# A change to a kernel

A Trainium2 kernel in raw Bass. Each change is traced through the code before it is run; then its result is given, and at the end why.

## The inputs

From the reference program:

~~~python
D_MODEL = 1024
BATCH = 1
SEQ = 1024
DEPTH = 2
DEC_BATCH = 8
DEC_SEQ = 8
PAST_LEN = 8192
PAGE_SIZE = 128
N_AB_LAYERS = (DEPTH + 1) // 2
N_CD_LAYERS = DEPTH // 2
D_A = D_MODEL // 2
CONV_A = 3
N_HEADS_B = 8
NOPE_DIM = 64
ROPE_DIM = 32
V_DIM = 64
Q_RANK = 384
KV_RANK = 256
ROPE_THETA = 10000.0
Q_BLOCK = 128
D_C = D_MODEL // 2
CONV_C = 31
D_D = D_MODEL // 2
G_D = 8
CHUNK = 128
D_FF = ((8 * D_MODEL // 3 + 255) // 256) * 256
D_IN_AB = 3 * D_A + Q_RANK + KV_RANK + ROPE_DIM
D_MIX_AB = D_A + N_HEADS_B * V_DIM
D_IN_CD = 2 * D_C + 2 * D_D
D_MIX_CD = D_C + D_D
EPS = 1e-6
NEG_INF = -1e30
SCALE_B = (NOPE_DIM + ROPE_DIM) ** -0.5
kernel_name = 'hybrid_shortconv_mla_conformer_gmlp_step'
~~~

The reference program's inputs, by name, type and shape:

~~~text
x_prompt: float32 [1, 1024, 1024]
x_sample: float32 [8, 8, 1024]
cache_ckv: float32 [1, 640, 128, 256]
cache_kpe: float32 [1, 640, 128, 32]
state_conv_a: float32 [1, 8, 2, 512]
state_conv_c: float32 [1, 8, 30, 512]
page_table: int32 [8, 64]
c_prompt: float32 [1, 1024]
c_sample: float32 [8, 1024]
w_mod: float32 [2, 1024, 6144]
b_mod: float32 [2, 6144]
norm_mix_pre: float32 [2, 1024]
norm_mix_post: float32 [2, 1024]
norm_ffn_pre: float32 [2, 1024]
norm_ffn_post: float32 [2, 1024]
w_in_ab: float32 [1, 1024, 2208]
conv_a_w: float32 [1, 3, 512]
q_norm: float32 [1, 384]
w_q_up: float32 [1, 384, 768]
kv_norm: float32 [1, 256]
w_kv_up: float32 [1, 256, 1024]
w_out_ab: float32 [1, 1024, 1024]
w_in_cd: float32 [1, 1024, 2048]
conv_c_w: float32 [1, 31, 512]
conv_c_b: float32 [1, 512]
ln_c_g: float32 [1, 512]
ln_c_b: float32 [1, 512]
ln_v_g: float32 [1, 512]
ln_v_b: float32 [1, 512]
w_spatial: float32 [1, 8, 128, 128]
b_spatial: float32 [1, 8, 128]
w_out_cd: float32 [1, 1024, 1024]
w_ffn_gate: float32 [2, 1024, 2816]
w_ffn_up: float32 [2, 1024, 2816]
w_ffn_down: float32 [2, 2816, 1024]
~~~

## The kernel

This version passes the check below. Parts that the changes do not touch are left out, as marked.

~~~python
from contextlib import ExitStack
import numpy as np
import concourse.bass as bass
from concourse import mybir
ALU = mybir.AluOpType
ACT = mybir.ActivationFunctionType
AX = mybir.AxisListType
F32 = mybir.dt.float32
F32R = mybir.dt.float32r
I32 = mybir.dt.int32
ds = bass.ds
P = 128
D = 1024
KD = D // P
NPR = 1024
NB, NT = 8, 8
NSA = NB * NT
T = NPR + NSA
Q = T // 4
DA = 512
KA = DA // P
NH, NOPE, ROPE, VD = 8, 64, 32, 64
QR, KR = 384, 256
QH = NOPE + ROPE
PAGE, NPG, PAST = 128, 64, 8192
CONVA, CONVC = 3, 31
# ... lines 27 to 31 left out
DIN_AB = 3 * DA + QR + KR + ROPE
DIN_CD = 4 * DA
EPS = 1e-6
SCALE = float(QH) ** -0.5
# ... lines 36 to 47 left out
M_SHM, M_SCM, M_GM, M_SHF, M_SCF, M_GF = 0, 8, 16, 24, 32, 40
NM = 48
# ... lines 50 to 125 left out
def sum_quarters(pe, c, bank, sq, start, stop):
    for q in range(4):
        ins = pe.matmul(c.ps[32 * q:32 * q + 32, bank, 0:Q], c.ones[:, 0:32], sq[:, q * Q:(q + 1) * Q],
# ... lines 129 to 135 left out
class Stream:
# ... lines 137 to 167 left out
    def products(self, pe, u, turn, n, HS, m=P):
# ... lines 169 to 171 left out
def three_pass(pe, ps, bank, w, HS, K, col, m, k0=0, k1=None):
# ... lines 173 to 213 left out
def stage_tail(c, HS, l, w_out, spill, nxt, out, ring, split, w_ahead):
# ... lines 215 to 221 left out
    with Stage(nc) as cm:
# ... lines 223 to 247 left out
        sig_done, gated, hid_hi, hid_lo, y_set, f_squared, f_taken, turned, o_copied = sems(
            nc, cm, "sig_done", "gated", "hid_hi", "hid_lo", "y_set", "f_squared", "f_taken", "turned", "o_copied")
# ... lines 250 to 267 left out
        def qs(q):
            return slice(q * Q, (q + 1) * Q)
# ... lines 270 to 384 left out
        def _(pe):
# ... lines 386 to 394 left out
            def product(n, b, t, slot, q):
                free(n)
                pe.wait_ge(w_lo, t + 1)
                wt = slots[slot].rearrange("p a (k n) -> p a k n", k=KD)
                for k in range(KD):
                    for j, (a, e) in enumerate(((0, 0), (0, 1), (1, 0))):
                        ins = pe.matmul(bank(b), wt[:, a, k, :], HS[:, e, k, qs(q)], start=(k == 0 and j == 0),
                                        stop=(k == KD - 1 and j == 2))
                ins.then_inc(computed, 1)
# ... lines 404 to 410 left out
            def sum_y(q):
# ... lines 412 to 414 left out
                pe.matmul(c.ps[:, 6, 0:Q], c.ones[:, :], y_sum(q), start=True, stop=True).then_inc(y_summed, 1)
            def sum_x(p, q):
# ... lines 417 to 420 left out
                pe.matmul(c.ps[:, 7, 0:Q], c.ones[:, :], x_sum[:, 0:Q], start=True, stop=True).then_inc(x_summed, 1)
            def add_f(q, d):
# ... lines 423 to 425 left out
                pe.matmul(c.ps[:, 6, 0:Q], c.ones[:, :], sqa[d % 2][:, :], start=(d == 0), stop=(d == KD - 1)
                          ).then_inc(f_taken, 1)
            for q in range(4):
                for d in range(KD):
# ... lines 430 to 435 left out
                    product(U.mix(d, q), U.mix(d, q), d, d, q)
            for q in range(4):
                for t in range(4):
# ... lines 439 to 444 left out
                    product(U.first(t, q), U.first(t, q), KD + t, early_slot(KD + t), q)
            with pe.Fori(1, NGRP - 1) as i:
                for q in range(4):
                    product(U.gate(i, 0, q), U.gate(0, 0, q), group_tile(i, 0), 0, q)
# ... lines 449 to 453 left out
                for q in range(4):
                    product(U.up(i, 0, q), U.up(0, 0, q), group_tile(i, 3), 3, q)
                for q in range(4):
                    product(U.gate(i, 1, q), U.gate(0, 1, q), group_tile(i, 4), 4, q)
                for q in range(4):
                    product(U.up(i, 1, q), U.up(0, 1, q), group_tile(i, 5), 5, q)
            def final(q):
                for t, pos in enumerate((0, 3, 4, 5)):
                    product(U.final(t, q), U.final(t, q), group_tile(NGRP - 1, pos), pos, q)
# ... lines 463 to 513 left out
        def _(act):
            def to_hi(t, slot, u, turn, done):
                if done is not None:
                    act.wait_ge(computed, done)
                act.wait_ge(w_in[u], 16 * turn + 16)
                act.activation(slots[slot][:, 0, :], raw[u][:, :], ACT.Copy).then_inc(w_hi, 1)
            def early_hi(t):
                to_hi(t, early_slot(t), early_raw[t], early_turn[t], U.mix(early_slot(t), 3) + 1 if t >= KD else None)
            def empty(d, q):
# ... lines 523 to 533 left out
                act.activation(dst, bank(n), ACT.Square, scale=D ** -0.5).then_inc(y_squared, 1)
                g = c.mod[:, NM * l + M_GM + d, 0:1]
                if q < 3:
                    act.activation(Y[:, d, qs(q)], bank(n), ACT.Copy, scale=g).then_inc(freed_act, 1)
                else:
                    act.activation(Y[:, d, 3 * Q:NPR], bank(n)[:, 0:QP], ACT.Copy, scale=g)
                    act.activation(Y[:, d, NPR:T], bank(n)[:, QP:Q], ACT.Copy).then_inc(freed_act, 1)
            def square_x(p, q, i):
# ... lines 542 to 558 left out
                act.activation(two(dst), Y[:, 2 * i:2 * i + 2, qs(q)], ACT.Square, scale=D ** -0.5).then_inc(x_squared, 1)
            def root_y(p, q):
# ... lines 561 to 567 left out
                act.activation(rs[0][:, :], c.ps[:, 6, 0:Q], ACT.Sqrt, bias=c.eps[:, 0:1]).then_inc(y_root, 1)
            def root_x(p, q):
# ... lines 570 to 575 left out
                act.activation(rs[1][:, :], c.ps[:, 7, 0:Q], ACT.Sqrt, bias=c.eps[:, 0:1]).then_inc(x_root, 1)
            def high(q, k):
                n = Q if q < 3 else QP
                act.wait_ge(h_made, 8 * q + k + 1)
                act.activation(HS[:, 0, k, q * Q:q * Q + n], h_first[k % 2][:, 0:n], ACT.Identity,
                               bias=c.mod[:, NM * l + M_SHF + k, 0:1]).then_inc(h_hi, 1)
            def scaled_high(q, k):
# ... lines 583 to 586 left out
                t, bias, scale = h_next[k % 4][:, 0:n], c.mod[:, m + shift + k, 0:1], c.mod[:, m + part + k, 0:1]
                act.activation(HS[:, 0, k, q * Q:q * Q + n], t, ACT.Identity, bias=bias, scale=scale)
                act.activation(t, t, ACT.Identity, bias=bias, scale=scale).then_inc(h_hi, 1)
# ... lines 590 to 644 left out
            def to_hi_group(i, pos, done):
                to_hi(None, pos, pos % 2, i * 3 + (1 + pos // 2), done)
# ... lines 647 to 693 left out
            def square_f(q, d):
                n = 8 * q + d
                act.wait_ge(y_set, n + 1)
                if n >= 2:
                    act.wait_ge(f_taken, n - 1)
                act.activation(sqa[d % 2][:, :], Y[:, d, qs(q)], ACT.Square, scale=D ** -0.5).then_inc(f_squared, 1)
# ... lines 700 to 716 left out
            for f in range(2):
                to_hi(None, 1 + f, f, T_LAST // 2 - 2, U.SEAM)
# ... lines 719 to 732 left out
            def next_high(k):
                layer, part, shift = nxt
                act.wait_ge(h_made, 32 + 24 + k + 1)
                act.activation(HS[:, 0, k, 3 * Q:NPR], h_next[k % 4][:, 0:QP], ACT.Identity,
                               bias=c.mod[:, NM * layer + shift + k, 0:1]).then_inc(h_hi, 1)
# ... lines 738 to 763 left out
        def _(pool):
            def to_lo(t, slot, u):
                pool.wait_ge(w_hi, t + 1)
                pool.tensor_tensor(slots[slot][:, 1, :], raw[u][:, :], slots[slot][:, 0, :].bitcast(F32), ALU.subtract
                                   ).then_inc(w_lo, 1)
            def early_lo(t):
                to_lo(t, early_slot(t), early_raw[t])
# ... lines 771 to 818 left out
            with pool.Fori(1, NGRP) as i:
                for pos in range(6):
                    to_lo(group_tile(i, pos), pos, pos % 2)
            for f in range(2):
                to_lo(T_LAST + f, 1 + f, f)
# ... lines 824 to 839 left out
        def _(dve):
# ... lines 841 to 845 left out
            def gate_samples(p, part):
# ... lines 847 to 849 left out
                else:
                    dve.wait_ge(y_set, 32)
# ... lines 852 to 1020 left out
            def finish(d, q):
                n = U.close(d, q)
                dve.wait_ge(computed, n + 1)
                dve.tensor_tensor(Y[:, d, qs(q)], Y[:, d, qs(q)], bank(n), ALU.add).then_inc(y_set, 1)
                dve.wait_ge(y_set, 8 * q + d + 1)
# ... lines 1026 to 1128 left out
def stage_begin(c, X, spill, x_spilled):
    nc = c.nc
    with Stage(nc) as cm:
# ... lines 1132 to 1134 left out
        san = tile(nc, cm, "state_a_nat", [16, DA])
        scn = tile(nc, cm, "state_c_nat", [120, 2, DA])
# ... lines 1137 to 1199 left out
        def _(pool):
            pool.memset(c.ones[:, :], 1.0).then_inc(ones_set, 1)
            pool.memset(c.eps[:, :], EPS).then_inc(ones_set, 1)
# ... lines 1203 to 1208 left out
        def _(act):
# ... lines 1210 to 1215 left out
            for t in range(XT + 1):
# ... lines 1217 to 1221 left out
                act.activation(square[0:n, :], src, ACT.Square, scale=D ** -0.5, accum_out=r[0:n, t:t + 1]
# ... lines 1223 to 1225 left out
            act.activation(r[:, 0:XT], r[:, 0:XT], ACT.Sqrt, bias=c.eps[:, 0:1]).then_inc(rooted, 1)
            act.activation(r[0:NSA, XT:XT + 1], r[0:NSA, XT:XT + 1], ACT.Sqrt, bias=c.eps[0:NSA, 0:1]).then_inc(rooted, 1)
# ... lines 1228 to 1243 left out
        def _(pe):
# ... lines 1245 to 1286 left out
            for t in range(XT + 1):
                n = held(t)
                ins = pe.matmul(c.ps[:, t // 4, (t % 4) * P:(t % 4) * P + n], c.ones[0:n, :], c.x_scale[0:n, t * P:t * P + n],
# ... lines 1290 to 1350 left out
def front_column(t):
# ... lines 1352 to 1354 left out
    return {"cq": 3 * DA, "ckv": 3 * DA + QR, "go": 0, "gi": DA, "xa": 2 * DA}[kind] + s * P
def stage_front(c, HS, ya, cq, ckv, kq, tab, ctok, spill, x_spilled):
# ... lines 1357 to 1363 left out
    NTL = NPR // P + 1
# ... lines 1365 to 1372 left out
    token_at = {34 + 2 * t: t for t in range(NTL)}
# ... lines 1374 to 1377 left out
    with Stage(nc) as cm:
# ... lines 1379 to 1383 left out
        last = tile(nc, cm, "z_last", [P, KA, 18])
        last_t = tile(nc, cm, "z_last_t", [18, DA])
# ... lines 1386 to 1405 left out
        def qs(q):
            return slice(q * Q, (q + 1) * Q)
# ... lines 1408 to 1417 left out
        def _(sp):
# ... lines 1419 to 1430 left out
            def store_tokens(t):
                sp.wait_ge(tok_copied, 2 * t + 2)
                if t < NTL - 1:
# ... lines 1434 to 1461 left out
        def _(pe):
            def product(n):
                t, q = units[n]
                if n >= NBK:
                    wait_free(pe, n - NBK)
                if t >= 2:
                    pe.wait_ge(w_lo, t - 1)
                if n < 16:
                    pe.wait_ge(h_lo, 8 * (q + 1) + (1 if q == 3 else 0))
                wt = w[t % NSL][:, :, :].rearrange("p a (k n) -> p a k n", k=KD)
                for k in range(KD):
                    for j, (a, e) in enumerate(((0, 0), (0, 1), (1, 0))):
                        ins = pe.matmul(bank(n), wt[:, a, k, :], HS[:, e, k, qs(q)], start=(k == 0 and j == 0),
                                        stop=(k == KD - 1 and j == 2))
                ins.then_inc(computed, 1)
            def sum_squares(j):
# ... lines 1478 to 1484 left out
                pe.matmul(c.ps[:, 5, 0:Q], c.ones[:, :], ss[j // 4][:, qs(q)], start=True, stop=True).then_inc(summed, 1)
# ... lines 1486 to 1492 left out
            def turn_tokens(t):
                n = P if t < NTL - 1 else NSA
# ... lines 1495 to 1516 left out
            for n in range(N + 2):
# ... lines 1518 to 1527 left out
                if n < N:
                    product(n)
            pe.wait_ge(last_set, KA)
            pe.wait_ge(tok_copied, 2 * NTL)
            for k in range(KA):
                ins = pe.transpose(c.ps[0:18, 5, k * P:(k + 1) * P], last[:, k, :], c.ident)
            ins.then_inc(last_turned, 1)
        @block.scalar
        def _(act):
            def first_high(k):
                act.wait_ge(h_made, k + 1)
                act.activation(HS[:, 0, k, 0:Q], hr[k % 4], ACT.Identity, bias=c.mod[:, M_SHM + k, 0:1]).then_inc(h_hi, 1)
            def high(q, k):
                n = Q if q < 3 else QP
                act.wait_ge(h_made, 8 * q + k + 1)
                t, bias, scale = hr[k % 4][:, 0:n], c.mod[:, M_SHM + k, 0:1], c.mod[:, M_SCM + k, 0:1]
                act.activation(HS[:, 0, k, q * Q:q * Q + n], t, ACT.Identity, bias=bias, scale=scale)
                act.activation(t, t, ACT.Identity, bias=bias, scale=scale).then_inc(h_hi, 1)
            def to_hi(t):
                if t >= 4:
                    act.wait_ge(computed, hi_after[t] + 1)
                act.wait_ge(w_in[t % 2], 16 * (t // 2 - 1) + 16)
                act.activation(w[t % NSL][:, 0, :], raw[t % 2][:, :], ACT.Copy).then_inc(w_hi, 1)
            def empty(n):
# ... lines 1552 to 1554 left out
                if kind in ("cq", "ckv"):
# ... lines 1556 to 1565 left out
                    act.activation(dst, bank(n), ACT.Square, scale=width ** -0.5).then_inc(squared, 1)
# ... lines 1567 to 1578 left out
            def root(j):
                act.wait_ge(summed, j + 1)
                act.activation(ss[j // 4][:, qs(j % 4)], c.ps[:, 5, 0:Q], ACT.Sqrt, bias=c.eps[:, 0:1]).then_inc(rooted, 1)
# ... lines 1582 to 1586 left out
            def copy_tokens(t):
                n = P if t < NTL - 1 else NSA
# ... lines 1589 to 1591 left out
                dst = ct[t % 2][:, :] if t < NTL - 1 else ctok[:, :]
# ... lines 1593 to 1596 left out
            to_hi(2)
            to_hi(3)
            act.wait_ge(x_spilled, 16)
            for n in range(N + 2):
                if n in sum_at:
                    root(sum_at[n])
# ... lines 1603 to 1606 left out
                if n < N:
# ... lines 1608 to 1616 left out
                    for t in range(4, NFT):
                        if hi_after[t] == n:
                            to_hi(t)
        @block.gpsimd
        def _(pool):
# ... lines 1622 to 1626 left out
            def to_lo(t):
                pool.wait_ge(w_hi, t - 1)
                pool.tensor_tensor(w[t % NSL][:, 1, :], raw[t % 2][:, :], w[t % NSL][:, 0, :].bitcast(F32), ALU.subtract
                                   ).then_inc(w_lo, 1)
            def add(n):
                t, q = units[n]
                m = square_slot(n)
                pool.wait_ge(squared, sum(FRONT[u][0] in ("cq", "ckv") for u, _ in units[:n + 1]))
                if m >= 1:
                    pool.wait_ge(added, m)
                acc = ss[t == 4][:, qs(q)]
                pool.tensor_tensor(acc, acc, sq[m % 2], ALU.add).then_inc(added, 1)
            to_lo(2)
            to_lo(3)
            for n in range(N):
# ... lines 1642 to 1647 left out
                for t in range(4, NFT):
                    if hi_after[t] == n:
                        to_lo(t)
        @block.vector
        def _(dve):
# ... lines 1653 to 1698 left out
            def conv(j):
# ... lines 1700 to 1708 left out
                dve.tensor_copy(last[:, j, 0:2], z[:, NPR - 2:NPR])
                step(dve.tensor_copy(last[:, j, 2:18].rearrange("p (b k) -> p b k", k=2), zs[:, :, 8:10]))
# ... lines 1711 to 1774 left out
            dve.tensor_copy(last_t[:, :], c.ps[0:18, 5, 0:DA]).then_inc(last_out, 1)
def stage_attention(c, cq, ckv, kq, tab, yb, qlat, qpe):
    nc = c.nc
    NQ = NPR // P
    NU = NH * NQ
    NP2 = NU // 2
    with Stage(nc) as cm:
# ... lines 1782 to 1809 left out
        for u in range(NU):
# ... lines 1811 to 1820 left out
        def _(pe):
# ... lines 1822 to 1906 left out
            for u in range(NU + 2):
                if u + 2 < NU:
                    scores(u + 2)
                if 1 <= u <= NU:
# ... lines 1911 to 1914 left out
        def _(act):
# ... lines 1916 to 1926 left out
            def exp(u):
# ... lines 1928 to 1933 left out
                act.activation(pr[u % 3][:, 0:n], sc[u % 2][:, 0:n], ACT.Exp, bias=st[u % 4][:, 1:2], scale=SCALE,
# ... lines 1935 to 1946 left out
            for u in range(NU + 3):
                if u < NU:
                    exp(u)
                if 2 <= u < NU + 2:
# ... lines 1951 to 1954 left out
        def _(dve):
# ... lines 1956 to 1979 left out
            def maxes(u):
# ... lines 1981 to 1991 left out
                dve.tensor_scalar(s[:, 1:2], s[:, 0:1], -SCALE, None, ALU.mult).then_inc(biased, 1)
# ... lines 1993 to 2002 left out
            for u in range(NU):
                invert(u)
                if u + 2 < NU:
                    maxes(u + 2)
        @block.gpsimd
        def _(pool):
# ... lines 2009 to 2019 left out
            for u in range(NU):
# ... lines 2021 to 2024 left out
def stage_paged(c, ckv, kq, ctok, qlat, qpe, yb, ring, w_next):
# ... lines 2026 to 2031 left out
    with Stage(nc) as cm:
# ... lines 2033 to 2062 left out
        S_ = c.ps[:, 4:6, 0:W // 2]
# ... lines 2064 to 2098 left out
        def _(pe):
# ... lines 2100 to 2123 left out
            def scores(g):
# ... lines 2125 to 2129 left out
                def latent(k):
                    for r in range(2):
                        for e in range(2):
                            last = pe.matmul(S_[64 * e:64 * e + 64, r, :],
                                             qlat[:, k, 2 * i + e, :, :].rearrange("p h t -> p (h t)"),
                                             cT[u][:, e, k, r * 2 * P:(r + 1) * 2 * P], start=(k == 0), stop=(k == 1))
                    return last
# ... lines 2137 to 2206 left out
        def _(act):
# ... lines 2208 to 2221 left out
            def exps(g):
# ... lines 2223 to 2225 left out
                act.activation(mx[u][:, 2:3], prev, ACT.Exp, bias=mx[u][:, 1:2], scale=SCALE)
                if g >= 2:
                    act.wait_ge(pt_turned, g - 1)
                act.activation(pr[u][:, :].rearrange("p (r n) -> p r n", r=2), S_, ACT.Exp, bias=mx[u][:, 1:2], scale=SCALE,
                               accum_out=mx[u][:, 3:4]).then_inc(exped, 1)
            act.wait_ge(own_step, 3)
            for i in range(NPAIR):
                act.activation(own_p[:, i, :], own[:, i * NSA:(i + 1) * NSA], ACT.Exp, bias=own_b[:, i:i + 1],
                               scale=SCALE, accum_out=ls[:, i:i + 1]).then_inc(own_exped, 1)
# ... lines 2235 to 2248 left out
        def _(dve):
# ... lines 2250 to 2255 left out
            def maxes(g):
# ... lines 2257 to 2263 left out
                dve.tensor_scalar(mx[u][:, 1:2], mx[u][:, 0:1], -SCALE, None, ALU.mult).then_inc(biased, 1)
# ... lines 2265 to 2285 left out
            step(dve.tensor_scalar(own_b[:, :], own_m[:, :], -SCALE, None, ALU.mult))
# ... lines 2287 to 2318 left out
CD_ORDER = (2, 3, 0, 1)
CD_TILES = [(kind, j) for j in range(KA) for kind in ("g", "a")] + [("v", s) for s in CD_SLOT] + [("u", s) for s in CD_SLOT]
CD_COLUMN = {"a": 0, "g": DA, "u": 2 * DA, "v": 3 * DA}
NTL = NPR // P + 1
TOKENS = [NTL - 1] + list(range(NTL - 1))
CD_UNITS = ([(kind, 0, q) for q in range(4) for kind in ("g", "a")]
            + [(kind, j, q) for j in range(1, KA) for kind in ("g", "a") for q in range(4)]
            + [("v", t, 0) for t in TOKENS] + [("s", t, 0) for t in TOKENS]
            + [("u", s, q) for q in CD_ORDER for s in ((0, 3, 2, 1) if q != CD_ORDER[3] else (0, 1, 3, 2))])
CD_AT = {u: n for n, u in enumerate(CD_UNITS)}
TAPS_P = (10, 11, 12, 13)
TAPS_V = tuple(CONVC - n for n in TAPS_P)
def stage_cd(c, HS, ring, w_next):
# ... lines 2332 to 2336 left out
    NV, NU = CD_AT["v", TOKENS[0], 0], CD_AT["u", 0, CD_ORDER[0]]
    NS = CD_AT["s", TOKENS[0], 0]
# ... lines 2339 to 2342 left out
    steps = [(0, d, h) for h in range(2) for d in range(TAPS_V[0])]
    steps += [(j, d, h) for j in (1, 2) for d in range(TAPS_V[j]) for h in range(2)]
    steps += [(3, d, h) for h in (1, 0) for d in range(TAPS_V[3])]
    products = [(0, i, h) for h in (0, 1) for i in range(TAPS_P[0])]
    products += [(j, i, None) for j in (1, 2) for i in range(TAPS_P[j])]
    products += [(3, i, h) for h in (1, 0) for i in range(TAPS_P[3])]
    steps_of = [2 * sum(TAPS_V[:j]) for j in range(KA + 1)]
    steps_mid = steps_of[3] + TAPS_V[3]
    adds_before = [sum(i > 0 for _, i, _ in products[:m]) for m in range(len(products) + 1)]
    adds_mid = adds_before[len(products) - TAPS_P[3]]
    adds_all = adds_before[-1]
    raw, wall = ring
    rows = {t: P if t < NTL - 1 else NSA for t in range(NTL)}
    def last_use(t):
        kind, j = CD_TILES[t]
        return NS - 1 if kind == "v" else at[kind, j, CD_ORDER[3] if kind == "u" else 3]
    hi_after = {t: last_use(t - 4) for t in range(4, len(CD_TILES) + 1)}
    hi_after[len(CD_TILES) + 1] = last_use(len(CD_TILES) - 1)
    hi_slot = {t: hi_after[t] if t < 12 else NS for t in range(4, len(CD_TILES))}
    def slot(t):
        return CD_SLOT[t % 4] if t < len(CD_TILES) else t - len(CD_TILES)
    def last_u(i):
        return NU + KA * i + KA - 1
    def steps_by(n):
        if n < 16:
            return max(0, min(steps_of[1], 4 * (n - 3)))
        if n < NV:
            return steps_of[1] + (steps_of[3] - 17 - steps_of[1]) * (n - 15) // 16
# ... lines 2371 to 2377 stand in the diff
        last = len(products) - 2 * TAPS_P[3]
# ... lines 2379 to 2385 stand in the diff
        j, i, h = products[m]
        d = TAPS_V[j] + i
        return d, HALF if h == 1 else d, HALF if h == 0 else NPR
    def windows_by(n):
        j = min(KA - 1, n // 8 - 1)
        return CONVC * j + min(CONVC, (7 if j == KA - 1 else 6) * (n - 8 * j - 7)) if n >= 8 else 0
    with Stage(nc) as cm:
        vn = tile(nc, cm, "v_tok", [P, NTL, DA])
        wmT = tile(nc, cm, "w_sp_t", [P, GD, P])
        wms = tile(nc, cm, "w_sp_s", [NSA, GD, NSA])
        bias = tile(nc, cm, "b_sp", [P, KA, P])
        zl = tile(nc, cm, "glu_3", [P, T])
        pacc = [tile(nc, cm, f"conv_part{u}", [P, T]) for u in range(2)]
        prod = [tile(nc, cm, f"tap_product{u}", [P, T]) for u in range(2)]
        zs = tile(nc, cm, "glu_hist_s", [P, NB, H0 + NT])
        last = tile(nc, cm, "glu_last", [P, KA, H0 + NSA])
        last_t = tile(nc, cm, "glu_last_t", [H0 + NSA, DA])
        stats = tile(nc, cm, "stats", [P, NTL, 6])
        mv = tile(nc, cm, "mean_var", [P, NTL, 2])
        rstd, nmr = mv[:, :, 1], mv[:, :, 0]
        Y = c.Y
        z = [Y[:, KA + j, :] for j in range(3)] + [zl[:, :]]
        gb = Y[0:NSA, KD - 1, 0:2 * DA].rearrange("p (a d) -> p a d", a=2)
        vs = Y[0:NSA, KD - 1, 0:DA]
        wn = vn[:, 0:2, :].rearrange("p t (g s) -> p (t g) s", s=P)
        window = vn[:, 4:8, :].rearrange("p t d -> p (t d)")[:, 0:NSA * CONVC].rearrange("p (b t k) -> p b t k", b=NB, t=NT)
        ysum = pacc[0]
        w_in = sems(nc, cm, "w_in0", "w_in1")
        (w_hi, w_lo, computed, freed_act, freed_dve, conv_step, prod_made, pool_added, y_set, zs_set, last_set, windowed,
         s_reduced, sp_in, w_turned, w_masked, rep_made, rep_set, bias_set) = sems(
            nc, cm, "w_hi", "w_lo", "computed", "freed_act", "freed_dve", "conv_step", "prod_made", "pool_added", "y_set",
# ... lines 2417 to 2421 left out
        (ln_added, ln_meant, centred, squared, ln_folded, ln_var, ln_root, ln_inv, ln_scaled, sig_done, shifted, yc_set, c_hi,
         c_lo, d_hi, d_lo) = sems(
            nc, cm, "ln_added", "ln_meant", "centred", "squared", "ln_folded", "ln_var", "ln_root", "ln_inv", "ln_scaled",
            "sig_done", "shifted", "yc_set", "c_hi", "c_lo", "d_hi", "d_lo")
        block = cm.enter_context(nc.Block())
        def qs(q):
            return slice(q * Q, (q + 1) * Q)
        def four(ap):
            return ap.rearrange("p (k n) -> p k n", k=KA)
        def bank(n):
            return c.ps[:, n % NBK, :]
        def wait_free(eng, n):
            eng.wait_ge(freed_act if by_act[n] else freed_dve, freed_count[n])
        def z_ready(eng, j, q=3):
            eng.wait_ge(freed_dve, freed_count[at["a", j, q]])
# ... lines 2437 to 2449 stand in the diff
        @block.sync
        def _(sp):
            def load(t):
                if t >= 2:
                    sp.wait_ge(w_lo, t - 1)
                if t < len(CD_TILES):
                    kind, j = CD_TILES[t]
                    src = w_cols(w_d, CD_COLUMN[kind] + j * P)
                else:
                    src = w_cols(w_next, (t - len(CD_TILES)) * P)
                sp.dma_start(raw[t % 2][:, :].rearrange("p (k n) -> p k n", k=KD), src).then_inc(w_in[t % 2], 16)
# ... lines 2461 to 2463 left out
            for g in range(GD):
                e = VD * (g % 2)
                sp.dma_start(bias[e:e + VD, g // 2, :], c.b_spatial[0, g:g + 1, :].partition_broadcast(VD)
# ... lines 2467 to 2485 left out
        def _(pe):
# ... lines 2487 to 2507 left out
            def spatial(n):
# ... lines 2509 to 2511 left out
                if t == NTL - 1:
                    pe.wait_ge(rep_set, 1)
                for g in range(GD):
                    e = VD * (g % 2)
                    wt = wmT[:, g, :] if t < NTL - 1 else wms[:, g, :]
# ... lines 2517 to 2530 left out
            def row_sums():
                pe.wait_ge(rep_set, 1)
                for g in range(GD):
                    e = VD * (g % 2)
                    ins = pe.matmul(c.ps[e:e + VD, 5, (g // 2) * P:(g // 2 + 1) * P], c.ones[:, 0:VD], wmT[:, g, :],
                                    start=True, stop=True)
                ins.then_inc(rep_made, 1)
            def turn_last():
                pe.wait_ge(last_set, KA)
                pe.wait_ge(bias_set, KA)
                for k in range(KA):
                    ins = pe.transpose(c.ps[0:H0 + NSA, 5, k * P:(k + 1) * P], last[:, k, :], c.ident)
# ... lines 2543 to 2552 left out
            def first_tokens():
                wait_free(pe, NV - NBK)
                wait_free(pe, NV + 1 - NBK)
                pe.wait_ge(w_lo, 3 * KA - 1)
                token_half(NV, 1)
                token_half(NV + 1, 1)
                pe.wait_ge(w_lo, 3 * KA)
                token_half(NV, 0).then_inc(computed, 1)
                token_half(NV + 1, 0).then_inc(computed, 1)
            def mean(i):
                q = CD_ORDER[i]
                pe.wait_ge(ln_added, 2 if q >= 2 else 4)
                pe.wait_ge(y_set, 4 if q >= 2 else 5)
                if q == 3:
                    pe.wait_ge(s_reduced, KA)
                if i == 0:
# ... lines 2569 to 2583 stand in the diff
                    turn_spatial(TURN[n])
                if n == REPEAT_AT:
                    repeat_rows()
                if n == ROW_SUMS_AT:
                    row_sums()
                if n == LAST_AT:
# ... lines 2590 to 2597 stand in the diff
                elif n != NV + 1:
                    if n >= NBK:
                        wait_free(pe, n - NBK)
                    if kind == "v":
                        tokens(n)
                    elif kind == "s":
                        spatial(n)
                    else:
                        columns(n)
        @block.scalar
        def _(act):
            def to_hi(t):
                if t >= 4:
                    act.wait_ge(computed, hi_after[t] + 1)
                act.wait_ge(w_in[t % 2], 16 * (t // 2))
                act.activation(wall[:, slot(t), 0, :], raw[t % 2][:, :], ACT.Copy).then_inc(w_hi, 1)
            def product(m):
                j, i, h = products[m]
                d, lo, hi = piece(m)
                z_ready(act, j, 1 if j == 0 and h == 0 else 3)
                if i == 0:
                    if j >= 2:
                        act.wait_ge(y_set, j - 1)
                    dst = pacc[j % 2]
                else:
                    a = adds_before[m]
                    if a >= 2:
                        act.wait_ge(pool_added, a - 1)
                    dst = prod[a % 2]
                act.activation(dst[:, lo:hi], z[j][:, lo - d:hi - d], ACT.Copy, scale=tap(j, d)).then_inc(prod_made, 1)
            def history(j):
# ... lines 2629 to 2633 left out
                act.activation(last[:, j, :], z[j][:, NPR - H0:T], ACT.Copy).then_inc(last_set, 1)
            def window_tap(m):
# ... lines 2636 to 2641 left out
                act.activation(window[:, :, :, k], zs[:, :, k:k + NT], ACT.Identity, bias=b, scale=tap(j, H0 - k)
# ... lines 2643 to 2647 left out
            def root(i):
                t = TOKENS[i]
                r = rows[t]
                act.wait_ge(v_aggr, i + 1)
                act.activation(rstd[0:r, t:t + 1], rstd[0:r, t:t + 1], ACT.Sqrt, bias=c.eps[0:r, 0:1]).then_inc(v_root, 1)
            def normalise(i):
                t = TOKENS[i]
                r = rows[t]
                act.wait_ge(v_inv, 2 * i + 2)
                if t in (0, 1):
                    act.wait_ge(w_turned, 2)
                if 4 <= t < 8:
                    act.wait_ge(s_reduced, KA)
                act.activation(vn[0:r, t, :], bank(NV + i)[0:r], ACT.Identity, bias=nmr[0:r, t:t + 1],
                               scale=rstd[0:r, t:t + 1]).then_inc(v_norm, 1)
                act.wait_ge(v_norm, i + 1)
                act.sem_inc(freed_act, 1)
            def square(i):
                act.wait_ge(centred, i + 1)
                if i == 0:
# ... lines 2668 to 2679 stand in the diff
                act.wait_ge(ln_scaled, i + 1)
                act.wait_ge(computed, NU)
                sg = four(sigmoids[i])
                for k in range(KA):
                    g, b = c.par[:, 1, R_LG + k:R_LG + k + 1], c.par[:, 1, R_LB + k:R_LB + k + 1]
                    act.activation(sg[:, k, :], Y[:, k, qs(q)], ACT.Sigmoid, bias=b, scale=g).then_inc(sig_done, 1)
                for k in range(KA):
                    g, b = c.par[:, 1, R_LG + k:R_LG + k + 1], c.par[:, 1, R_LB + k:R_LB + k + 1]
                    if k == 0:
                        act.wait_ge(sig_done, KA * i + KA)
                    act.activation(Y[:, k, qs(q)], Y[:, k, qs(q)], ACT.Identity, bias=b, scale=g).then_inc(shifted, 1)
            def high_d(i):
                q = CD_ORDER[i]
                act.wait_ge(computed, last_u(i) + 1)
                act.wait_ge(freed_dve, freed_count[last_u(i)])
                act.activation(HS[:, 0, KA:KD, qs(q)], Y[:, KA:KD, qs(q)], ACT.Copy).then_inc(d_hi, 1)
            def high_c(i):
                q = CD_ORDER[i]
                act.wait_ge(computed, last_u(i) + 1)
                act.wait_ge(yc_set, i + 1)
                act.activation(HS[:, 0, 0:KA, qs(q)], Y[:, 0:KA, qs(q)], ACT.Copy).then_inc(c_hi, 1)
            act.sem_inc(w_hi, 2)
            for n in range(NU):
                if n == 2:
                    to_hi(2)
                    to_hi(3)
                for j in range(KA):
                    if n == 8 * j + 8:
                        history(j)
                kind = CD_UNITS[n][0]
                if kind == "g":
# ... lines 2711 to 2746 stand in the diff
            to_hi(len(CD_TILES))
            silu(3)
            high_c(2)
            to_hi(len(CD_TILES) + 1)
            high_d(3)
            high_c(3)
        @block.gpsimd
        def _(pool):
            def to_lo(t):
                pool.wait_ge(w_hi, t + 1)
                pool.tensor_tensor(wall[:, slot(t), 1, :], raw[t % 2][:, :], wall[:, slot(t), 0, :].bitcast(F32), ALU.subtract
                                   ).then_inc(w_lo, 1)
            def add(m):
                j, i, _ = products[m]
                if i == 0:
                    return
                _, lo, hi = piece(m)
                a = adds_before[m]
                pool.wait_ge(prod_made, m + 1)
                if a >= 1:
                    pool.wait_ge(pool_added, a)
                acc = pacc[j % 2][:, lo:hi]
                pool.tensor_tensor(acc, acc, prod[a % 2][:, lo:hi], ALU.add).then_inc(pool_added, 1)
            def fold(q):
                pool.wait_ge(squared, q + 1)
                s = squares[q]
# ... lines 2773 to 2775 left out
            def low_c(i):
                q = CD_ORDER[i]
# ... lines 2778 to 2780 left out
            for u in range(2):
                pool.memset(pacc[u][:, 0:TAPS_V[u]], 0.0).then_inc(cleared, 1)
            def sum_three(h):
                e = slice(HALF, T) if h else slice(0, HALF)
                pool.wait_ge(y_set, 3)
                pool.wait_ge(s_reduced, 3)
                pool.tensor_tensor(ysum[:, e], Y[:, 0, e], Y[:, 1, e], ALU.add).then_inc(ln_added, 1)
                pool.wait_ge(ln_added, 1 if h else 3)
                pool.tensor_tensor(ysum[:, e], ysum[:, e], Y[:, 2, e], ALU.add).then_inc(ln_added, 1)
            pool.sem_inc(w_lo, 2)
            to_lo(2)
            for n in range(NS):
                for m in range(products_by(n - 1), products_by(n)):
                    add(m)
                if n == 6:
                    to_lo(3)
                for t in range(4, 12):
                    if hi_slot[t] == n:
# ... lines 2799 to 2811 stand in the diff
            low_c(1)
            to_lo(len(CD_TILES))
            to_lo(len(CD_TILES) + 1)
            low_c(2)
        @block.vector
        def _(dve):
            def step(m):
                j, d, h = steps[m]
                if j == 0:
                    z_ready(dve, 0, 2 * h + 1)
                    if d >= 1:
                        dve.wait_ge(conv_step, m)
                else:
                    if d == 0:
                        z_ready(dve, j)
                        dve.wait_ge(y_set, j)
# ... lines 2828 to 2838 left out
            def finish(j):
                dve.wait_ge(conv_step, steps_of[j + 1])
                dve.wait_ge(pool_added, adds_of(j + 1))
                dve.tensor_tensor(Y[:, j, 0:NPR].rearrange("p (h n) -> p h n", h=2), c.ps[:, 6:8, :],
                                  pacc[j % 2][:, 0:NPR].rearrange("p (h n) -> p h n", h=2), ALU.add).then_inc(y_set, 1)
            def finish_half(h):
                e = slice(h * HALF, (h + 1) * HALF)
                dve.wait_ge(conv_step, steps_mid if h else steps_of[4])
                dve.wait_ge(pool_added, adds_mid if h else adds_all)
                dve.tensor_tensor(Y[:, 3, e], c.ps[:, 6 + h, :], pacc[1][:, e], ALU.add).then_inc(y_set, 1)
# ... lines 2849 to 2852 left out
            def stat(i):
                t = TOKENS[i]
                r = rows[t]
                dve.wait_ge(computed, NV + i + 1)
                dve.bn_stats(stats[0:r, t, :], bank(NV + i)[0:r]).then_inc(v_stats, 1)
# ... lines 2858 to 2867 left out
            def sample_rows():
                dve.wait_ge(v_norm, 1)
                dve.wait_ge(sp_in, 16 * (GD + 3))
                dve.tensor_tensor(vs, vn[0:NSA, NTL - 1, :], gb[:, 0, :], ALU.mult).then_inc(vs_step, 1)
# ... lines 2872 to 2885 left out
            def row_bias():
                dve.wait_ge(rep_made, 2)
                for k in range(KA):
                    dve.scalar_tensor_tensor(out=bias[:, k, :], in0=c.ps[:, 5, k * P:(k + 1) * P],
                                             scalar=c.par[:, 1, R_VB + k:R_VB + k + 1], in1=bias[:, k, :],
                                             op0=ALU.mult, op1=ALU.add).then_inc(bias_set, 1)
            def spatial(n):
                t = CD_UNITS[n][1]
                dve.wait_ge(computed, n + 1)
                if n == NS:
                    dve.wait_ge(y_set, 3)
# ... lines 2897 to 2900 left out
                for k in range(KA):
                    g = c.par[:, 1, R_VG + k:R_VG + k + 1]
                    if t < NTL - 1:
                        ins = dve.scalar_tensor_tensor(out=Y[:, KA + k, t * P:(t + 1) * P], in0=bank(n)[:, k * P:(k + 1) * P],
                                                       scalar=g, in1=bias[:, k, :], op0=ALU.mult, op1=ALU.add)
                    else:
                        src = bank(n)[:, k * NSA:(k + 1) * NSA].rearrange("p (b t) -> p b t", b=NB)
                        bb = bias[:, k, 0:NT].unsqueeze(1).broadcast_to([P, NB, NT])
# ... lines 2909 to 2915 left out
                dve.tensor_tensor(z[j][:, qs(q)], bank(n)[:, 0:Q], z[j][:, qs(q)], ALU.mult).then_inc(freed_dve, 1)
            def take_u(n):
                _, s, q = CD_UNITS[n]
                dve.wait_ge(computed, n + 1)
                dve.wait_ge(freed_dve, freed_count[NU - 1])
                dve.tensor_tensor(Y[:, KA + s, qs(q)], bank(n)[:, 0:Q], Y[:, KA + s, qs(q)], ALU.mult).then_inc(freed_dve, 1)
            def centre(i):
                q = CD_ORDER[i]
                dve.wait_ge(ln_meant, i + 1)
                m = c.ps[:, 5, 0:Q].unsqueeze(1).broadcast_to([P, KA, Q])
                dve.scalar_tensor_tensor(out=Y[:, 0:KA, qs(q)], in0=m, scalar=-1.0 / DA, in1=Y[:, 0:KA, qs(q)],
# ... lines 2927 to 2933 stand in the diff
                dve.wait_ge(squared, i + 1)
                dve.tensor_tensor(Y[:, 0:KA, qs(q)], Y[:, 0:KA, qs(q)], r.unsqueeze(1).broadcast_to([P, KA, Q]), ALU.mult
                                  ).then_inc(ln_scaled, 1)
            def gated(i):
                q = CD_ORDER[i]
                dve.wait_ge(shifted, KA * i + KA)
                dve.tensor_tensor(Y[:, 0:KA, qs(q)], Y[:, 0:KA, qs(q)], four(sigmoids[i]), ALU.mult).then_inc(yc_set, 1)
            def low_d(i):
                q = CD_ORDER[i]
                dve.wait_ge(d_hi, i + 1)
                dve.tensor_tensor(HS[:, 1, KA:KD, qs(q)], Y[:, KA:KD, qs(q)], HS[:, 0, KA:KD, qs(q)].bitcast(F32), ALU.subtract
                                  ).then_inc(d_lo, 1)
            def low_c(i):
                q = CD_ORDER[i]
# ... lines 2948 to 2950 left out
            for n in range(N):
# ... lines 2952 to 2957 left out
                for j in range(KA):
                    if n == (8 * j + 14 if j < KA - 1 else NV + 6):
                        reduce(j)
                kind = CD_UNITS[n][0]
                if NV + 2 <= n <= NS + 1:
                    invert(n - NV - 2)
                if NV + 1 <= n <= NS:
                    stat(n - NV - 1)
                if n == NV + 3:
                    sample_rows()
                for m in range(steps_by(n - 1), steps_by(n)):
                    step(m)
                    if m + 1 in steps_of[1:3]:
                        finish(steps_of.index(m + 1) - 1)
                if n < NS and steps_by(n - 1) < steps_of[3] <= steps_by(n):
                    finish(2)
                if n < NS and steps_by(n - 1) < steps_mid <= steps_by(n):
                    finish_half(1)
                if kind == "a":
                    take_a(n)
# ... lines 2978 to 2989 stand in the diff
                    gated(GATED[n])
                if kind == "u":
                    take_u(n)
                if n in LOW_D:
                    low_d(LOW_D[n])
            gated(3)
            low_d(3)
            low_c(3)
def build(nc, a, o):
    c = Core(nc, a, o)
    c.n_phys = a["cache_ckv"].shape[1]
    spill = nc.dram_tensor("x_spill", (P, KD, T), F32).ap()
    with ExitStack() as cm:
        c.ps = cm.enter_context(nc.psum_tensor("ps", [P, 8, 512], F32))
        c.cst = tile(nc, cm, "cst", [P, NC])
        c.ones = tile(nc, cm, "ones", [P, P])
        c.eps = tile(nc, cm, "eps", [P, 1])
# ... lines 3007 to 3026 left out
        with ExitStack() as sc:
# ... lines 3028 to 3030 left out
            with ExitStack() as fr:
# ... lines 3032 to 3038 left out
                HS = tile(nc, fr, "HS_in", [P, 2, KD, T], F32R, side="right")
# ... lines 3040 to 3048 left out
        HS = tile(nc, cm, "HS", [P, 2, KD, T], F32R, side="right")
# ... lines 3050 to 3080 left out
OUTS = [("y_prompt", (1, NPR, D)), ("y_sample", (NB, NT, D)), ("new_a_p", (1, 1, CONVA - 1, DA)),
        ("new_ckv_p", (1, 1, NPR, KR)), ("new_kpe_p", (1, 1, NPR, ROPE)), ("new_c_p", (1, 1, CONVC - 1, DA)),
        ("new_a_s", (1, NB, CONVA - 1, DA)), ("new_ckv_s", (1, NB, NT, KR)), ("new_kpe_s", (1, NB, NT, ROPE)),
        ("new_c_s", (1, NB, CONVC - 1, DA)), ("new_v_s", (1, NB, NT, DA))]
# ... lines 3085 to 3098 left out
~~~

## The check

Each version is built for the chip and then run in the instruction-level simulator with its race detector on. The run must end, and the outputs must be finite and agree with the reference within bounds. A version can fail by a data race, a semaphore race, a deadlock, NaN or inf, wrong values, a read of memory that it has not written, or a refusal by the build. The simulator fills memory that was never written with NaN and refuses most reads of bytes that still belong to an earlier tile.

## Change 1, to the kernel above

~~~diff
--- before.py
+++ after.py
@@ -2371,7 +2371,9 @@
         k = n - NV + 1
         if k <= 3:
             return steps_of[3] - 17 + 17 * k // 3
-        return min(steps_of[4], steps_of[3] + TAPS_V[3] * (k - 3) // 3)
+        if n < NU:
+            return min(steps_mid, steps_of[3] + TAPS_V[3] * (k - 3) // 3)
+        return min(steps_of[4], steps_mid + 3 * (n - NU + 1))
     def products_by(n):
         if n < 16:
             return max(0, min(2 * TAPS_P[0], 2 * (n - 4)))
@@ -2379,7 +2381,9 @@
         if n < NV:
             return 2 * TAPS_P[0] + (last - 7 - 2 * TAPS_P[0]) * (n - 15) // 16
         k = n - NV + 1
-        return last - 7 + 7 * k // 3 if k <= 3 else min(len(products), last + TAPS_P[3] * (k - 3) // 3)
+        if k <= 3:
+            return last - 7 + 7 * k // 3
+        return last + TAPS_P[3] * (k - 3) // 3 if k <= 6 else last + TAPS_P[3] + 4
     def adds_of(j):
         return adds_before[products.index((j, 0, None if j in (1, 2) else j // 3))]
     def piece(m):
@@ -2437,13 +2441,15 @@
         def tap(j, d):
             m = KA * (H0 - d) + j
             return c.par[:, 2, m:m + 1]
-        MEAN = {NS + 2: 0, NS + 6: 1, NU + 2: 2, NU + 4: 3}
-        VAR = {NU: 0, NU + 3: 1, NU + 6: 2, NU + 8: 3}
-        CENTRE = {NS + 2: 0, NS + 6: 1, NU + 3: 2, NU + 5: 3}
-        SCALE = {NU + 2: 0, NU + 5: 1, NU + 8: 2, NU + 10: 3}
-        GATED = {NU + 6: 0, NU + 9: 1, NU + 13: 2}
-        LOW_D = {NU + 7: 0, NU + 11: 1, NU + 15: 2}
-        squares = [prod[0][:, :], pacc[1][:, :], zl[:, :], prod[0][:, :]]
+        MEAN = {NS + 2: 0, NS + 6: 1, NU + 6: 2, NU + 7: 3}
+        VAR = {NU + 4: (0, 1), NU + 10: (2,), NU + 12: (3,)}
+        CENTRE = {NS + 2: 0, NS + 6: 1, NU + 7: 2, NU + 8: 3}
+        SCALE = {NU + 6: 0, NU + 7: 1, NU + 12: 2, NU + 13: 3}
+        GATED = {NU + 9: 0, NU + 11: 1, NU + 14: 2}
+        LOW_D = {NU + 8: 0, NU + 11: 1, NU + 15: 2}
+        VAR_BANK = (7, 5, 7, 6)
+        LATE = len(products) - TAPS_P[3] + 4
+        squares = [prod[0][:, :], prod[1][:, :], pacc[1][:, :], zl[:, :]]
         sigmoids = [vn[:, :, :].rearrange("p t d -> p (t d)")[:, q * T:(q + 1) * T] for q in range(4)]
         TURN = {16: 0, 21: 1}
         REPEAT_AT, ROW_SUMS_AT, LAST_AT, LAST_OUT_AT = 26, 30, NV + 4, NV + 6
@@ -2569,15 +2575,21 @@
                     pe.wait_ge(last_out, 1)
                 else:
                     pe.wait_ge(centred, i)
+                if i == 2:
+                    pe.wait_ge(ln_root, 2)
                 pe.matmul(c.ps[:, 5, 0:Q], c.ones[:, :], ysum[:, qs(q)], start=True, stop=False)
                 pe.matmul(c.ps[:, 5, 0:Q], c.ones[:, :], Y[:, 3, qs(q)], start=False, stop=True).then_inc(ln_meant, 1)
             def variance(i):
                 pe.wait_ge(ln_folded, 2 * i + 2)
-                if i < 2:
-                    pe.wait_ge(y_set, 4 + i)
-                else:
-                    pe.wait_ge(ln_root, i - 1)
-                pe.matmul(c.ps[:, 7 - i % 2, 0:Q], c.ones[:, :], squares[i][:, 0:Q], start=True, stop=True).then_inc(ln_var, 1)
+                if i == 0:
+                    pe.wait_ge(y_set, 4)
+                if i == 1:
+                    pe.wait_ge(centred, 2)
+                if i == 2:
+                    pe.wait_ge(ln_root, 1)
+                if i == 3:
+                    pe.wait_ge(y_set, 5)
+                pe.matmul(c.ps[:, VAR_BANK[i], 0:Q], c.ones[:, :], squares[i][:, 0:Q], start=True, stop=True).then_inc(ln_var, 1)
             pe.sem_inc(computed, CD_AHEAD)
             for n in range(CD_AHEAD, N):
                 if n in TURN:
@@ -2590,8 +2602,8 @@
                     turn_last()
                 if n in MEAN:
                     mean(MEAN[n])
-                if n in VAR:
-                    variance(VAR[n])
+                for i in VAR.get(n, ()):
+                    variance(i)
                 kind = CD_UNITS[n][0]
                 if n == NV:
                     first_tokens()
@@ -2668,12 +2680,10 @@
                     act.wait_ge(pool_added, adds_all)
                 if i == 1:
                     act.wait_ge(y_set, 5)
-                if i == 3:
-                    act.wait_ge(ln_var, 1)
                 act.activation(four(squares[i]), Y[:, 0:KA, qs(CD_ORDER[i])], ACT.Square).then_inc(squared, 1)
             def ln_sqrt(i):
                 act.wait_ge(ln_var, i + 1)
-                act.activation(prod[1][:, qs(i)], c.ps[:, 7 - i % 2, 0:Q], ACT.Sqrt, bias=c.eps[:, 0:1], scale=1.0 / DA
+                act.activation(pacc[0][:, qs(CD_ORDER[i])], c.ps[:, VAR_BANK[i], 0:Q], ACT.Sqrt, bias=c.eps[:, 0:1], scale=1.0 / DA
                                ).then_inc(ln_root, 1)
             def silu(i):
                 q = CD_ORDER[i]
@@ -2711,36 +2721,49 @@
                     gate(n)
                 for m in range(products_by(n - 1), products_by(n)):
                     product(m)
-                    if m == products_by(n - 1) and NV < n < NS:
+                    if m == products_by(n - 1) and NV < n < NS - 2:
                         root(n - NV - 1)
+                if n == NS - 2:
+                    product(LATE)
+                    root(n - NV - 1)
+                if n == NS - 1:
+                    root(n - NV - 1)
                 if NV + 1 < n < NS:
                     normalise(n - NV - 2)
+                if n == NS - 2:
+                    product(LATE + 1)
+                if n == NS - 1:
+                    product(LATE + 2)
                 for m in range(windows_by(n - 1), windows_by(n)):
                     window_tap(m)
                 if n == NS:
+                    root(NTL - 1)
                     normalise(NTL - 2)
+                    product(LATE + 3)
+                    normalise(NTL - 1)
                     to_hi(12)
-                    root(NTL - 1)
-                    normalise(NTL - 1)
+                    product(LATE + 4)
+                    to_hi(13)
+                    for m in range(LATE + 5, len(products)):
+                        product(m)
                 for t in range(4, 12):
                     if hi_slot[t] == n:
                         to_hi(t)
-            to_hi(13)
+            to_hi(14)
+            to_hi(15)
             square(0)
             square(1)
-            to_hi(14)
-            to_hi(15)
             ln_sqrt(0)
             ln_sqrt(1)
+            high_d(0)
             silu(0)
             square(2)
-            high_d(0)
             silu(1)
             square(3)
             high_c(0)
+            high_d(1)
             ln_sqrt(2)
             ln_sqrt(3)
-            high_d(1)
             high_c(1)
             silu(2)
             high_d(2)
@@ -2799,13 +2822,18 @@
                         to_lo(t)
                 if n == NV + 5:
                     sum_three(1)
-            sum_three(0)
+            for m in range(LATE, LATE + 4):
+                add(m)
             to_lo(12)
+            add(LATE + 4)
             to_lo(13)
+            for m in range(LATE + 5, len(products)):
+                add(m)
+            to_lo(14)
+            to_lo(15)
             fold(0)
             fold(1)
-            to_lo(14)
-            to_lo(15)
+            sum_three(0)
             fold(2)
             fold(3)
             low_c(0)
@@ -2927,7 +2955,7 @@
                                          op0=ALU.mult, op1=ALU.add).then_inc(centred, 1)
             def scale(i):
                 q = CD_ORDER[i]
-                r = prod[1][:, qs(i)]
+                r = pacc[0][:, qs(q)]
                 dve.wait_ge(ln_root, i + 1)
                 dve.reciprocal(r, r).then_inc(ln_inv, 1)
                 dve.wait_ge(ln_inv, i + 1)
@@ -2978,12 +3006,14 @@
                 if n == LAST_OUT_AT:
                     dve.wait_ge(last_turned, 1)
                     dve.tensor_copy(last_t[:, :], c.ps[0:H0 + NSA, 5, 0:DA]).then_inc(last_out, 1)
-                if n in CENTRE:
+                if n in CENTRE and n < NU:
                     centre(CENTRE[n])
                 if kind == "s":
                     spatial(n)
-                if n == NU:
+                if n == NU + 5:
                     finish_half(0)
+                if n in CENTRE and n >= NU:
+                    centre(CENTRE[n])
                 if n in SCALE:
                     scale(SCALE[n])
                 if n in GATED:
~~~

### Trace

1. The diff, in order.
- `steps_by`: spreads the last vector taps (conv of j=3, half 0, bank 6) over the "u" units, 3 per unit.
- `products_by`: stops at `LATE`, which leaves 9 ACT products for explicit placement.
- Tables: new MEAN, VAR, CENTRE, SCALE, GATED and LOW_D positions; new `VAR_BANK` and `LATE`; `squares` becomes prod0, prod1, pacc1, zl.
- `mean(2)`: adds a wait on `ln_root` 2 for bank 5.
- `variance`: banks 7, 5, 7, 6 with new waits; the PE loop may now run two variances at one unit.
- `square`: drops the i==3 wait. `ln_sqrt` writes pacc[0] instead of prod[1].
- ACT: products, roots, `to_hi`, `high_d` reordered.
- Pool: late adds, `to_lo`, folds and `sum_three(0)` reordered.
- DVE: `scale` reads pacc[0]; `finish_half(0)` moves from NU to NU+5; late centres follow it.

2. Unit numbers. The list has 8 + 24 = 32 "g"/"a" units, so NV=32. Nine tokens give "v" 32..40, NS=41, "s" 41..49, NU=50, and sixteen "u" units 50..65.

3. Vector taps. TAPS_V = (21, 20, 19, 18). `steps_mid = steps_of[3] + 18`, and 18 steps remain. At n=50 the bound is steps_mid+3, at n=52 steps_mid+9, at n=55 steps_mid+18 = steps_of[4]. At n=NU+5=55 every step has been issued, and `finish_half(0)` waits `steps_of[4]`. The count agrees. `finish_half(1)` needs `n < NS` and reaches steps_mid at k=6, n=37; y_set becomes 4 there.

4. Products. TAPS_P[3]=13. At k=6 the bound is last+13, and from k=7 (n=38) it is last+17 = LATE, since len = last+26 and LATE = len-13+4. ACT then issues LATE at n=39, +1 at 39, +2 at 40, +3 and +4 at 41, then +5..+8. All 9 appear once, in order. Pool adds up to LATE in the loop, then LATE..+3, +4, +5..+8. Does ACT's wait `pool_added >= a - 1` stall against pool's `to_lo`? Inside the pool loop only t<12 is handled, whose hi_slot is `last_use(t-4)` of a "g"/"a" tile, at most 31. Product LATE+4 needs add LATE+2, which precedes `to_lo(12)`. No cycle.

5. Roots. At n=38 root(5) goes with the first product; n=39 root(6), n=40 root(7), n=41 root(8). `normalise` runs 0..6 up to n=40, then 7 and 8. Each is issued once and after its root.

6. Bank reuse. Variance(0) uses bank 7 after `y_set` 4, when `finish_half(1)` has read it. Variance(1) uses bank 5 after `centred` 2, the last read of mean(1). Mean(2) waits `ln_root` 2, the read by `ln_sqrt(1)`. Variance(2) waits `ln_root` 1; variance(3) in bank 6 waits `y_set` 5. The banks are closed.

7. pacc[0] as root storage. `ln_sqrt(0)` writes columns 544..815 and `ln_sqrt(1)` 816..1087; mean(0) and mean(1) read those columns earlier on PE, and `ln_var` follows them. The Trainium skill's TensorE page states that MATMULs complete in program order. `sum_three(0)` touches columns of half 0 only (0..511), disjoint. `ln_sqrt(2)` writes 0..271 after mean(2) read them. Closed.

8. The printed waits around `square`. The diff keeps as context:
`if i == 1:` / `act.wait_ge(y_set, 5)`.
Under the old table squares[1] was pacc[1], which `finish_half(0)` reads; now pacc[1] is squares[2]. Since square(2) follows square(1) on ACT, the data stays ordered. The cost is that square(1) waits for `finish_half(0)`, the fifth y_set: finish(0), finish(1), finish(2), finish_half(1), finish_half(0).

9. Can that fifth increment arrive before PE needs square(1)? PE at n=NU+4=54 runs `for i in VAR.get(n, ())` with (0, 1), before the unit's own `columns(n)`. Variance(0) waits `ln_folded` 2 and `y_set` 4: fold(0) needs `squared` 1, square(0) needs `centred` 1 and `pool_added` adds_all. Centre(0) is at NS+2 and all adds precede the folds. It is met. Variance(1) begins with `pe.wait_ge(ln_folded, 2 * i + 2)`, value 4. Two increments per fold match variance(0)'s 2, so value 4 needs fold(1), which starts with `pool.wait_ge(squared, q + 1)`, value 2. `squared` 2 comes from square(1).

10. Square(1) waits `y_set` 5. On DVE `if n == NU + 5: finish_half(0)` sits in iteration 55. Iteration 54 ends with `take_u(54)`, which does `dve.wait_ge(computed, n + 1)`, value 55. `computed` starts at CD_AHEAD and rises by one per unit, so 55 is the increment of PE unit 54. On PE that unit's `columns(54)` stands behind variance(1) in the same iteration.

11. The loop is: PE variance(1) → ln_folded 4 → pool fold(1) → squared 2 → ACT square(1) → y_set 5 → DVE finish_half(0) → after take_u(54) → computed 55 → PE columns(54), behind variance(1). Might something else supply y_set 5 earlier? The explicit wait 5 in `mean`, and 5 in the added wait for bank 6, use it as the mark of `finish_half(0)`, and no other printed line increments it in that range. In the old code `finish_half(0)` stood at NU while variance(1) stood at NU+3, so the chain was open; now the producer is one unit after the consumer. PE's running ahead cannot help, since it blocks at 54 itself.

12. The remaining order. `sum_three(0)` after fold(1) feeds mean(2) at NU+6, later than the blocked point. The late centres stand behind `finish_half(0)`. Neither breaks the cycle.

13. Weighing. The bank moves, buffer moves and counts close. The cycle in step 11 is built from fixed queue orders and holds on every schedule: PE, pool, ACT and DVE should all stop around unit 54. No earlier race was found in the printed lines. The forecast is a deadlock.

Verdict before the run: it deadlocks (chance of passing: 4 in 100).

### Result

The version deadlocked.

~~~text
DeadlockException: Deadlock detected!
simulate(): machine quiescent with 10 timeline(s) still parked — deadlock:
  Core 0: PL waits for ACT, ACT waits for DVE, DVE waits for PE, PE waits for PL.
  The program has branches, so an instruction said to be still to come may never run.
  Core 0: PL is stuck at I-20979 (TensorTensor, kernel.py:2796): squared_18539 (Sem136) is 1 and must be >= 2. ACT I-20661 (Activation, kernel.py:2683) would add 1, but ACT is stuck at it; 2 more instructions would add to it.
  Core 0: ACT is stuck at I-20661 (Activation, kernel.py:2683): y_set_18513 (Sem111) is 4 and must be >= 5. DVE I-21607 (TensorTensor, kernel.py:2876) would add 1, but comes 6 instructions after I-21597, where DVE is stuck.
  Core 0: DVE is stuck at I-21597 (EventSemaphore, just before kernel.py:2949): computed_18507 (Sem105) is 54 and must be >= 55. PE I-19865 (Matmult, kernel.py:2501) would add 1, but comes 26 instructions after I-19838, where PE is stuck; 11 more instructions would add to it.
  Core 0: PE is stuck at I-19838 (EventSemaphore, just before kernel.py:2592): ln_folded_18540 (Sem137) is 2 and must
~~~

## Trying a fix

Steps 9 to 11 found it: PL misses squared 2, ACT y_set 5, DVE computed 55, PE (line cut) ln_folded. The stale `if i == 1:` guards `pacc[1]`, now `squares[2]`; `square(1)` writes `prod[1]`, already covered by `adds_all`. The wait belongs to `square(2)`.

~~~diff
--- before.py
+++ after.py
@@ -2679,5 +2679,5 @@
                 if i == 0:
                     act.wait_ge(pool_added, adds_all)
-                if i == 1:
+                if i == 2:
                     act.wait_ge(y_set, 5)
                 act.activation(four(squares[i]), Y[:, 0:KA, qs(CD_ORDER[i])], ACT.Square).then_inc(squared, 1)
~~~

Variance(1) can finish at unit 54, so `finish_half(0)` follows in iteration 55. `square(2)` needs `centred` 3, which DVE gives in iteration 57, after the fifth `y_set`, so the moved wait closes no cycle and covers `pacc[1]` and then `zl`. The later means, scales and gates trace forward. The main risk is a race in the rearranged buffers or left-out lines that the deadlock hid; passing is likely. Chance of passing: 85 in 100.

The patched version passed the check.

The run confirms that moving the wait removes the deadlock and that no race or wrong value was hidden behind it in the check; the patched version was not run on a chip. The patch cures the fault and gives up no part of the change. The moved wait adds no order: `square(2)` waits for `centred` 3, and `centre(2)` follows `mean(2)`, which already waits for `y_set` 5. No other printed place needs mending.

## Why change 1 failed

The deciding rule is that each engine's stream stays in order, so a wait whose producer stands behind the waiter's own consumer is never met. It comes from the code and the message. Before the change `finish_half(0)` stood at `NU` and `variance(1)` at `NU + 3`, which kept the chain open.

The Trainium skill's page on debugging hangs names unsatisfiable semaphore waits as a cause of kernel hangs, so a chip would hang too (not run).

The trace in hindsight. The forecast of a deadlock was right, and steps 9 to 11 decided it. The counts hold when recounted: NV = 32, NS = 41, NU = 50; `steps_mid` at n = 37, and 18 more steps by n = 55; LATE = last + 17, leaving 9 products.

Step 9's two increments per fold rested on left-out lines of `fold`; the printed wait `2 * i + 2` and the reported value 2 agree with it. Step 8 already found that `square(1)` no longer writes the buffer that its wait protects.

The first run settles that nothing stopped the version earlier. The patched version passed, which bears out the bank moves, buffer moves and counts that the trace called closed; no second fault appeared.

To carry over. When a table of scratch buffers is permuted and the producer of a guarded semaphore count is moved later, check that each index-keyed wait such as `if i == 1:` still belongs to the buffer it protects. Then follow its producer back through every engine's order to see whether it stands behind the waiter's own consumer.
